# A change to a kernel

A Trainium2 kernel in raw Bass. Each change is traced through the code before it is run; then its result is given, and at the end why.

## The inputs

From the reference program:

~~~python
D_MODEL = 1024
BATCH = 1
SEQ = 128
DEPTH = 2
DEC_BATCH = 1
DEC_SEQ = 256
PAST_LEN = 128
GRID_W = 64
N_ATTN_LAYERS = (DEPTH + 1) // 2
N_FOURIER_LAYERS = DEPTH // 2
HEAD_DIM = 64
ATTN_WIDTH = D_MODEL // 2
N_HEADS = ATTN_WIDTH // HEAD_DIM
N_KV_HEADS = N_HEADS // 4
KV_GROUPS = N_HEADS // N_KV_HEADS
KV_WIDTH = N_KV_HEADS * HEAD_DIM
WINDOW = 128
Q_BLOCK = 128
POOL_WINDOWS = (2, 4, 8, 16)
POOL_GROUPS = len(POOL_WINDOWS)
POOL_WIDTH = D_MODEL // 2
POOL_GROUP_DIM = POOL_WIDTH // POOL_GROUPS
MIX_IN_A = ATTN_WIDTH + 2 * KV_WIDTH + POOL_WIDTH
MIX_OUT_A = ATTN_WIDTH + POOL_WIDTH
FOURIER_GROUPS = 4
FOURIER_WIDTH = D_MODEL
FOURIER_GROUP_DIM = FOURIER_WIDTH // FOURIER_GROUPS
N_EXPERT_GROUPS = 4
EXPERTS_PER_GROUP = 4
N_EXPERTS = N_EXPERT_GROUPS * EXPERTS_PER_GROUP
TOP_K = 2
D_EXPERT = D_MODEL // 2
ROPE_THETA = 10000.0
EPS = 1e-6
NEG = -1e30
kernel_name = "hybrid_dit_window_pool_fourier_hmoe_step"
~~~

The reference program's inputs, by name, type and shape:

~~~text
x_prompt: float32 [1, 128, 1024]
x_sample: float32 [1, 256, 1024]
cache_k: float32 [1, 1, 128, 2, 64]
cache_v: float32 [1, 1, 128, 2, 64]
c: float32 [1, 1024]
c_ctx: float32 [1024]
ada_w: float32 [2, 1024, 6144]
ada_b: float32 [2, 6144]
norm_mix: float32 [2, 1024]
norm_ffn: float32 [2, 1024]
a_w_in: float32 [1, 1024, 1280]
a_q_norm: float32 [1, 64]
a_k_norm: float32 [1, 64]
a_sink: float32 [1, 8]
pool_w: float32 [1, 4, 128, 128]
pool_scale: float32 [1, 512]
a_w_out: float32 [1, 1024, 1024]
f_w_in: float32 [1, 1024, 1024]
f_w_out: float32 [1, 1024, 1024]
router_g_w: float32 [2, 1024, 4]
router_g_b: float32 [2, 4]
router_e_w: float32 [2, 1024, 16]
router_e_b: float32 [2, 16]
moe_w1: float32 [2, 16, 1024, 512]
moe_w3: float32 [2, 16, 1024, 512]
moe_w2: float32 [2, 16, 512, 1024]
~~~

## The kernel

This version passes the check below. Parts that the changes do not touch are left out, as marked.

~~~python
from contextlib import ExitStack
import concourse.bass as bass
from concourse import mybir
import numpy as np
F32 = mybir.dt.float32
BF16 = mybir.dt.bfloat16
I32 = mybir.dt.int32
ALU = mybir.AluOpType
ACT = mybir.ActivationFunctionType
AX = mybir.AxisListType
P = 128
D = 1024
KT = D // P
L = 2
SEQ = 128
DEC = 256
TOK = SEQ + DEC
NT = TOK // P
# ... lines 19 to 25 left out
NPG = 4
# ... lines 27 to 34 left out
FG = 4
FD = D // FG
HALF = 512
BLK = 64
PAIRS = 2 * TOK
NPAIR = NE // 2
NOV = (PAIRS - NE) // BLK
NTHR = -(-TOK // BLK) - 1
EPS = 1e-6
GRID_W = 64
WINDOW = 128
LOWEST = -3.0e38
# ... lines 47 to 53 stand in the diff
MIX_GATE = [ADA.index((l, 4)) for l in range(L)]
LAST_GATE = [ADA.index((l, 10)) for l in range(L)]
def constant_columns():
    out = {}
    p = np.arange(P)
    out["ident"] = np.eye(P)
# ... lines 60 to 63 left out
    rows = {
        "iota": np.arange(2 * BLK),
        "eps": [EPS],
        "desc": np.arange(NG, 0, -1),
        "limit": BLK * np.arange(1, NTHR + 1),
        "tri": (np.arange(NE)[None, :] < np.arange(NE)[:, None]).astype(float).ravel(),
        "jrow": np.arange(NOV),
        "first": BLK * np.arange(NE),
        "shift": BLK * NE - BLK - BLK * np.arange(NE),
# ... lines 73 to 76 left out
def attention_columns():
# ... lines 78 to 93 left out
    def band(T, w):
        t = np.arange(T)
        lo, hi = np.clip(t - w // 2, 0, T), np.clip(t + w // 2, 0, T)
        s = np.arange(T)[:, None]
        m = ((s >= lo) & (s < hi)) / (hi - lo).astype(float) - np.eye(T)
# ... lines 99 to 101 left out
    out["band_lat"] = lat.reshape(NPG, 2, P, DEC).transpose(2, 0, 1, 3).reshape(P, -1)
    return out
FH = FD // 2
FEATURE_SLOTS = np.arange(FH)
FREQ_SLOTS = np.concatenate([np.arange(0, FH, 2), np.arange(1, FH, 2)])
def slot_order(slots):
    partners = np.where(slots == 0, FH, FD - slots)
    return np.concatenate([g * FD + np.concatenate([slots, partners]) for g in range(FG)])
def fourier_columns():
# ... lines 111 to 117 left out
    middle = np.cos(np.pi * FEATURE_SLOTS)[:, None] * FD ** -0.5
    of_differences = np.zeros((FH, FH // 2))
    of_differences[0, :] = FD ** -0.5
    out["sums"] = np.concatenate([middle, of_sums], 1)
# ... lines 122 to 139 left out
class Turns:
    def __init__(self, banks):
        self.banks, self.at, self.filled = banks, 0, 0
        self.emptied = {"act": 0, "dve": 0}
        self.last = {}
        self.of = {}
    def fill(self, key, who, bank=None):
        if bank is None:
            bank = self.banks[self.at % len(self.banks)]
            self.at += 1
        self.filled += 1
        before = None
        if bank in self.last:
            _, _, who0, k0, _ = self.of[self.last[bank]]
            assert k0 is not None
            before = (who0, k0)
        self.of[key] = [bank, self.filled, who, None, before]
        self.last[bank] = key
    def empty(self, key):
        who = self.of[key][2]
        self.emptied[who] += 1
        self.of[key][3] = self.emptied[who]
    def add(self, key, who, bank=None):
        self.fill(key, who, bank)
        self.empty(key)
    def all_free(self):
        self.at = 0
        self.last = {}
def plan():
    t = Turns(list(range(7)))
    marks = {}
    def ada_product(n):
        t.add(("ada", n), "act")
# ... lines 173 to 178 left out
    def ada(n0, n1):
        for n in range(n0, n1):
            ada_product(n)
            if n > n0:
                ada_read(n - 1)
        ada_read(n1 - 1)
# ... lines 185 to 189 left out
        for hh in range(2):
# ... lines 191 to 212 left out
    for n in range(3):
        ada_product(n)
        if n > 0:
            ada_read(n - 1)
    norm(0, 0, 1, step=t.fill)
    ada_product(3)
    ada_read(2)
    ada_read(3)
    for i in range(2):
        for q in range(2):
            t.empty(("norm", 0, i, q))
    norm(0, 2)
    for c in range(len(W_IN_COLS)):
        for i in range(NT):
            t.add(("z", c, i), "act" if i % 2 or c == 2 else "dve")
    for g in range(NPG):
        t.add(("pool", g), "act")
        if g > 0:
            t.add(("pooled", g - 1), "act")
    t.add(("pooled", NPG - 1), "act")
    ada(4, 7)
# ... lines 234 to 239 left out
    def values(i, half):
        for n in range(4 * half, 4 * half + 4):
            t.add(("PT", i, n), "act")
        if half:
            t.add(("oT", i), "dve", bank=7)
    scores(0, 0)
    scores(0, 1)
    ada(7, 9)
    scores(1, 0)
    ada_product(9)
# ... lines 250 to 252 left out
    ada_product(10)
# ... lines 254 to 256 left out
    ada(11, 13)
    values(1, 0)
    ada_product(13)
    scores(2, 1)
    ada_read(13)
    ada(14, 16)
    values(1, 1)
    ada_product(16)
    values(2, 0)
    ada_read(16)
    ada_product(17)
# ... lines 268 to 273 left out
    ada_product(20)
    norm(2, 0)
    ada_product(21)
    norm(2, 1, 2)
    ada_read(20)
# ... lines 279 to 290 stand in the diff
    return t.of, marks
def build(nc, x_prompt, x_sample, cache_k, cache_v, c, c_ctx, ada_w, ada_b, norm_mix, norm_ffn,
          a_w_in, a_q_norm, a_k_norm, a_sink, pool_w, pool_scale, a_w_out, f_w_in, f_w_out,
          router_g_w, router_g_b, router_e_w, router_e_b, moe_w1, moe_w3, moe_w2,
          const, att_const, four_const, y_prompt, y_sample, new_k, new_v):
    turn, marks = plan()
# ... lines 297 to 300 left out
    for n in W_IN_COLS:
# ... lines 302 to 320 left out
    R_MIX, R_FFN, R_CCTX, R_C, R_PS = 0, L * KT, 2 * L * KT, 2 * L * KT + KT, 2 * L * KT + 2 * KT
    N_ROWS = R_PS + NPG
    N_BROWS = L * 6 * KT
    ctx = ExitStack()
    with ctx:
        def sb(name, shape, dt=F32):
            return ctx.enter_context(nc.sbuf_tensor(name, shape, dt))
        def sem(name):
            return ctx.enter_context(nc.semaphore(name))
# ... lines 330 to 332 left out
        T = sb("T", [P, KT, TOK])
        Z = sb("Z", [P, 7424])
# ... lines 335 to 337 left out
        before_bf, ones_bf = (sb(f"{k}_bf", [P, P], BF16)[:, :] for k in ("before", "ones"))
# ... lines 339 to 345 left out
        cond = sb("cond", [P, KT, 32])
        mcol = sb("mcol", [P, L, 6, KT, 2])
        router_w = sb("router_w", [P, L, KT, 32])
# ... lines 349 to 352 left out
        pool_ws = sb("pool_ws", [P, NPG, P])
# ... lines 354 to 366 left out
        PC = sb("PC", [P, NH, P])
        pooled = PC[:, 0:6, :].rearrange("p a n -> p (a n)").rearrange("p (b n) -> p b n", b=2)
# ... lines 369 to 386 left out
        uT = hflat.rearrange("p (c n) -> p c n", c=KT)
        VW = 2 * FH + 1
# ... lines 389 to 396 left out
        xT = zone(2 * KT * B2).rearrange("p (b k s) -> p b k s", b=2, k=KT)
# ... lines 398 to 448 left out
        banks = [ctx.enter_context(nc.psum_tensor(f"bank{i}", [P, HALF], F32)) for i in range(8)]
        psU, psT = banks[0:2]
        psC = psU
        psX, psD, psK = banks[2:4], banks[4:6], banks[6:8]
        arrived = [sem(f"arrived{i}") for i in range(NS)]
        small_in = sem("small_in")
        params_in = sem("params_in")
        x_in = sem("x_in")
        special_in = sem("special_in")
        special_free = sem("special_free")
        full = sem("full")
        act_emptied = sem("act_emptied")
        dve_emptied = sem("dve_emptied")
        emptied = {"act": act_emptied, "dve": dve_emptied}
        cond_rows = sem("cond_rows")
        cols_ready = sem("cols_ready")
        zeroed = sem("zeroed")
        normed = sem("normed")
        affine_ready = sem("affine_ready")
        rms_ready = sem("rms_ready")
        qk_squares = sem("qk_squares")
        qk_sums = sem("qk_sums")
        qk_rms_ready = sem("qk_rms_ready")
        qk_ready = sem("qk_ready")
        kv_out_ready = sem("kv_out_ready")
        p_max = sem("p_max")
        p_exp = sem("p_exp")
        p_ready = sem("p_ready")
        pv_done = sem("pv_done")
        x_ready = sem("x_ready")
        g_shifted = sem("g_shifted")
# ... lines 480 to 485 stand in the diff
        kv_out_done = sem("kv_out_done")
        steps = ("sel_ready",
                 "weighted",
                 "gathered",
                 "x_cols",
# ... lines 491 to 501 left out
        pairs = [{k: sem(f"{k}_{l}") for k in steps} for l in range(L)]
        overs = [{k: sem(f"over_{k}_{l}") for k in steps + ("weights", "done")} for l in range(L)]
        block = ctx.enter_context(nc.Block())
        def last_use(n):
            for l in range(L):
                q = n - n_exp[l]
                if 0 <= q < 3 * NE:
                    p, m = q // 6, q % 6
                    if m < 4:
                        return pairs[l]["up_full"], 2 * p + m // 2 + 1
                    return pairs[l]["down_full"], p + 1
            for m in range(len(ADA)):
                if ada_at(m) == n:
                    return full, turn[("ada", m)][1]
            for first, keys in ((N_WIN, [("z", c, NT - 1) for c in range(len(W_IN_COLS))]),
                                (N_WOUT, [("out", 0, c, NT - 1) for c in range(2)]),
                                (N_FIN, [("uT", 4 * c + 3) for c in range(2)]),
                                (N_FOUT, [("out", 1, c, NT - 1) for c in range(2)])):
                if first <= n < first + len(keys):
                    return full, turn[keys[n - first]][1]
        def read_turn(n):
            return turn[("gate", n, 1) if ADA[n][1] in GATE_CHUNKS else ("adaT", n)]
        def stage_bank(key, e):
            bank, n, who, k, before = turn[key]
            taken[who] += 1
            assert k == taken[who], "an engine empties its banks in the plan's order"
            e.wait_ge(full, n)
            return banks[bank]
# ... lines 530 to 535 left out
        def _(sp):
            def weights(n, src):
                if n >= NS:
                    sp.wait_ge(*last_use(n - NS))
                w = src.shape[2]
                dst = ring[:, n % NS, 0:KT * w].rearrange("p (k n) -> p k n", k=KT)
                sp.dma_start(dst, src).then_inc(arrived[n % NS], 16)
            by_chunk = lambda a: a.rearrange("(k p) -> k p", p=P)
            for l in range(L):
                small_load(sp, rows[R_MIX + l * KT:R_MIX + (l + 1) * KT, :], by_chunk(norm_mix[l]), small_in)
                small_load(sp, rows[R_FFN + l * KT:R_FFN + (l + 1) * KT, :], by_chunk(norm_ffn[l]), small_in)
            small_load(sp, rows[R_CCTX:R_CCTX + KT, :], by_chunk(c_ctx), small_in)
            small_load(sp, rows[R_C:R_C + KT, :], by_chunk(c[0]), small_in)
            small_load(sp, rows[R_PS:R_PS + NPG, :], by_chunk(pool_scale[0]), small_in)
            small_load(sp, brows[:, :], ada_b.rearrange("l (k p) -> (l k) p", p=P), small_in)
# ... lines 551 to 556 stand in the diff
                    for n, src in enumerate(before1):
                        weights(N_MIX1 + n, src)
                def expert(e, k, w):
                    n = n0 + k
                    kk = KT if k < 4 else FC
                    dst = ring[:, n % NS, :].rearrange("p (k n) -> p k n", k=kk)
                    sp.dma_start(dst, w[l, bass.ds(e, 1), :, :].rearrange("a (k p) n -> p (a k) n", p=P))\
                      .then_inc(arrived[n % NS], 16)
                items = [(0, moe_w1), (0, moe_w3), (1, moe_w1), (1, moe_w3), (0, moe_w2), (1, moe_w2)]
                for k, (u, w) in enumerate(items):
                    sp.wait_ge(*last_use(n0 + k - NS))
                    expert(u, k, w)
                with sp.Fori(1, NPAIR - 1) as i:
                    for k, (u, w) in enumerate(items):
                        if k < 4:
                            sp.wait_ge(s["up_full"], i * 2 + (k // 2 - 1))
                        else:
                            sp.wait_ge(s["down_full"], i)
                        expert(i * 2 + u, k, w)
                for k, (u, w) in enumerate(items[:5]):
                    if k < 4:
                        sp.wait_ge(s["up_full"], 2 * (NPAIR - 1) + k // 2 - 1)
                    else:
                        sp.wait_ge(s["down_full"], NPAIR - 1)
# ... lines 581 to 583 left out
                sp.dma_start(dst[:, 0:FC // 2], src[:, 0:FC // 2]).then_inc(arrived[(n0 + 5) % NS], 16)
                sp.dma_start(dst[:, FC // 2:], src[:, FC // 2:]).then_inc(late_half, 16)
                sp.wait_ge(plan_ready, l + 1)
                blocks = sp.value_load(plan_i[0:1, NOV:NOV + 1], min_val=0, max_val=NOV)
                with sp.If(blocks > 0):
                    with sp.Fori(0, NOV) as j:
                        with sp.If(j < blocks):
                            sp.wait_ge(s["down_full"], NPAIR)
                            sp.wait_ge(o["done"], j + 1)
                            ex = sp.value_load(plan_i[0:1, bass.ds(j, 1)], min_val=0, max_val=NE - 1)
                            for m, w in enumerate((moe_w1, moe_w3, moe_w2)):
                                kk = KT if m < 2 else FC
                                dst = ring[:, m, :].rearrange("p (k n) -> p k n", k=kk)
                                sp.dma_start(dst, w[l, bass.ds(ex, 1), :, :].rearrange("a (k p) n -> p (a k) n", p=P))\
                                  .then_inc(o["weights"], 16)
                sp.wait_ge(o["done"], blocks + 1)
            for i in range(NT):
                sp.wait_ge(x_ready, 3 * NT + i + 1)
                dst = y_prompt[0] if i == 0 else y_sample[0, (i - 1) * P:i * P, :]
                sp.dma_start(dst, x[:, i, :]).then_inc(out_done, 16)
            sp.wait_ge(out_done, 16 * NT)
            sp.wait_ge(kv_out_done, 32)
        @block.gpsimd
        def _(gp):
            gp.memset(router_w[:, :, :, :], 0.0)
            gp.memset(cond[:, :, :], 0.0).then_inc(zeroed, 1)
            gp.wait_ge(kv_out_ready, 1)
            gp.dma_start(new_k[0, 0].rearrange("s h d -> s (h d)"), qk[:, 0, AW:QKW]).then_inc(kv_out_done, 16)
            gp.dma_start(new_v[0, 0].rearrange("s h d -> s (h d)"), z[:, 0, AW + KVW:AW + 2 * KVW]).then_inc(kv_out_done, 16)
            for l in range(L):
                last = turn[("tokens", l, NT - 1, 1)]
                gp.wait_ge(full, last[1])
# ... lines 616 to 623 stand in the diff
                small_load(act, router_w[:, l, :, NG:NG + NE], router_e_w[l].rearrange("(k p) n -> p k n", p=P), params_in)
                small_load(act, router_b[:, l, 0:NG], router_g_b[l:l + 1, :].to_broadcast([P, NG]), params_in)
                small_load(act, router_b[:, l, NG:], router_e_b[l:l + 1, :].to_broadcast([P, NE]), params_in)
            small_load(act, sink_in[:, :], a_sink[0:1, :].to_broadcast([P, NH]), params_in)
            small_load(act, qk_gain[:, 0, :], a_q_norm[0:1, :].to_broadcast([P, HD]), params_in)
            small_load(act, qk_gain[:, 1, :], a_k_norm[0:1, :].to_broadcast([P, HD]), params_in)
# ... lines 630 to 633 left out
            def emptied_inc(ins):
                ins.then_inc(act_emptied, 1)
            def rms(s, t):
# ... lines 637 to 639 left out
                act.drain()
                act.activation(stat[:, 1, t:t + 1], stat[:, 0, t:t + 1], ACT.Sqrt, scale=1.0 / D, bias=con("eps"))\
                   .then_inc(rms_ready, 1)
            def ada_product(n):
                b = stage_bank(("ada", n), act)
                if n >= 2:
                    act.wait_ge(full, read_turn(n - 2)[1])
                emptied_inc(act.activation(ada_row[:, n % 2, :], b[:, :], ACT.Copy))
            def ada_read(n):
                l, cc = ADA[n]
                if cc in GATE_CHUNKS:
                    s = 2 * l + (cc >= 10)
                    if s > 0:
                        act.wait_ge(x_ready, NT * s)
                    for k in range(2):
                        b = stage_bank(("gate", n, k), act)
                        emptied_inc(act.activation(gate_b[:, k, HALF * (cc % 2):HALF * (cc % 2 + 1)], b[:, :], ACT.Copy))
            def ada(n0, n1):
                for n in range(n0, n1):
                    ada_product(n)
                    if n > n0:
                        ada_read(n - 1)
                ada_read(n1 - 1)
            def affine(s, t):
                l, f = s // 2, s % 2
                act.wait_ge(affine_ready, s + 1)
                b = stage_bank(("norm", s, t, 0), act)
                c = min(t, 1)
                for k in range(4):
                    last = act.activation(T[:, k, t * P:(t + 1) * P], b[:, k * P:(k + 1) * P], ACT.Identity,
                                          scale=mcol[:, l, 3 * f + 1, k, c:c + 1], bias=mcol[:, l, 3 * f, k, c:c + 1])
                emptied_inc(last)
            def norm_ffn_act(l):
# ... lines 673 to 678 left out
                ada_product(LAST_GATE[l])
                affine(s, 2)
            def exps(i, half):
                act.wait_ge(p_max, 2 * i + half + 1)
                w = SEQ if i == 0 else TOK
# ... lines 684 to 688 left out
            def turned(i, half):
                w = SEQ if i == 0 else TOK
                for n in range(4 * half, 4 * half + 4):
                    b = stage_bank(("PT", i, n), act)
                    if NH * i + n >= 4:
                        act.wait_ge(pv_done, (NH * i + n) // 2 - 1)
# ... lines 695 to 704 stand in the diff
                if turn[("z", cc, i)][2] == "act":
                    b = stage_bank(("z", cc, i), act)
                    w, a = W_IN_COLS[cc], sum(W_IN_COLS[:cc])
                    emptied_inc(act.activation(z[:, i, a:a + w], b[:, 0:w], ACT.Copy))
            for cc in range(2):
                for i in range(NT):
                    z_copy(cc, i)
            act.wait_ge(dve_emptied, turn[("z", 1, 2)][3])
            act.wait_ge(act_emptied, turn[("z", 1, 1)][3])
# ... lines 714 to 718 left out
            for g in range(NPG + 1):
                if g < NPG:
                    b = stage_bank(("pool", g), act)
                    if g >= 2:
                        act.wait_ge(full, turn[("pooled", g - 2)][1])
                    emptied_inc(act.activation(pooled[:, g % 2, :], b[:, 0:TOK], ACT.Copy))
                if g > 0:
                    b = stage_bank(("pooled", g - 1), act)
                    emptied_inc(act.activation(T[:, 4 + g - 1, :], b[:, 0:TOK], ACT.Identity,
                                               scale=colv[:, R_PS + g - 1:R_PS + g]))
            ada(4, 7)
            for cc in range(NH // 2):
                b = stage_bank(("qT", cc), act)
                emptied_inc(act.activation(qT[:, cc, :], b[:, 0:TOK], ACT.Copy))
            b = stage_bank("kT", act)
            emptied_inc(act.activation(kT, b[:, 0:TOK + PAST], ACT.Copy))
            exps(0, 0)
            exps(0, 1)
            ada(7, 9)
            ada_product(9)
            turned(0, 0)
            exps(1, 0)
            ada_product(10)
            turned(0, 1)
            exps(1, 1)
            ada(11, 13)
            turned(1, 0)
            exps(2, 0)
            ada_product(13)
            ada(14, 16)
            turned(1, 1)
            exps(2, 1)
            ada_product(16)
            turned(2, 0)
            ada_product(17)
            turned(2, 1)
            def tokens(l, i):
                for hh in range(2):
                    b = stage_bank(("tokens", l, i, hh), act)
                    emptied_inc(act.activation(h[:, i, HALF * hh:HALF * (hh + 1)], b[:, :], ACT.Copy))
            def moe(l):
                def up_copy(s, e, u):
                    act.wait_ge(s["up_full"], e + 1)
                    act.activation(up_s[:, u, :], psU[:, :], ACT.Copy).then_inc(s["up_out"], 1)
                def silu(s, e):
                    act.wait_ge(s["mid_full"], e + 1)
                    mid = psT[:, :].rearrange("p (k s) -> p k s", k=FC)
                    act.activation(sil, mid[:, :, 0:BLK], ACT.Silu).then_inc(s["silu_out"], 1)
                def comb_copy(s, p, b, w):
                    act.wait_ge(s["comb_full"], p + 1)
                    act.activation(Cs[0:w, b, :], psC[0:w, 0:TOK], ACT.Copy).then_inc(s["comb_out"], 1)
                def down_copy(s, p, w):
                    act.wait_ge(s["down_full"], p + 1)
                    out = ys if s is pairs[l] else ys_over
                    for hh in range(2):
                        last = act.activation(out[0:w, HALF * hh:HALF * (hh + 1)], psD[hh][0:w, :], ACT.Copy)
                    last.then_inc(s["down_out"], 1)
                def pair(p, b):
                    for u in range(2):
                        up_copy(pairs[l], p * 2 + u, u)
# ... lines 779 to 784 stand in the diff
                act.wait_ge(plan_ready, l + 1)
                blocks = act.value_load(plan_i[0:1, NOV:NOV + 1], min_val=0, max_val=NOV)
                with act.If(blocks > 0):
                    with act.Fori(0, NOV) as j:
                        with act.If(j < blocks):
                            up_copy(overs[l], j, 0)
                            silu(overs[l], j)
                            comb_copy(overs[l], j, 0, BLK)
                            down_copy(overs[l], j, BLK)
            for l in range(L):
                if l == 1:
                    rms(2, 0)
                    ada_product(20)
# ... lines 798 to 800 left out
                    ada_product(21)
                    affine(2, 1)
                    affine(2, 2)
                    ada_read(20)
                    ada_read(21)
# ... lines 806 to 824 stand in the diff
                emptied_inc(act.activation(lrow, b[:, 0:TOK], ACT.Copy))
                tokens(l, 1)
                tokens(l, 2)
                n = LAST_GATE[l]
                ada_product(n + 1)
# ... lines 830 to 839 left out
        def _(dve):
            def settle():
                dve.drain()
            def emptied_inc(ins):
                ins.then_inc(dve_emptied, 1)
# ... lines 845 to 851 left out
            def affine(s, t):
                l, f = s // 2, s % 2
                b = stage_bank(("norm", s, t, 1), dve)
                c = min(t, 1)
                for k in range(4):
                    last = dve.tensor_scalar(T[:, 4 + k, t * P:(t + 1) * P], b[:, k * P:(k + 1) * P],
                                             mcol[:, l, 3 * f + 1, 4 + k, c:c + 1], mcol[:, l, 3 * f, 4 + k, c:c + 1],
                                             ALU.mult, ALU.add)
                emptied_inc(last)
            def ada_read(n):
                l, cc = ADA[n]
                if cc in GATE_CHUNKS:
                    return
                b = stage_bank(("adaT", n), dve)
                src = b[:, :].rearrange("p (s q r) -> p s r q", s=4, q=4)[:, :, 0:2, :]
                k0 = 4 * (cc % 2)
                emptied_inc(dve.tensor_reduce(mcol[:, l, cc // 2, k0:k0 + 4, :], src, AX.X, ALU.add))
                if cc in (3, 9):
                    f = cc // 6
                    settle()
                    bias = bcol[:, (6 * l + 3 * f) * KT:(6 * l + 3 * f + 2) * KT]
                    m = mcol[:, l, 3 * f:3 * f + 2].rearrange("p v k c -> p (v k) c")
                    dve.tensor_tensor(m, m, bias.unsqueeze(2).to_broadcast([P, 2 * KT, 2]), ALU.add)
                    settle()
                    r = (R_MIX, R_FFN)[f]
                    gain = colv[:, r + l * KT:r + (l + 1) * KT].unsqueeze(2).to_broadcast([P, KT, 2])
# ... lines 878 to 880 left out
            def ada(n0, n1):
                for n in range(n0, n1):
                    ada_read(n)
            def gated_add(l):
                dve.wait_ge(act_emptied, turn[("gate", MIX_GATE[l] + 1, 1)][3])
                for hh in range(2):
                    for i in range(NT):
                        b = stage_bank(("out", l, hh, i), dve)
                        cs = slice(HALF * hh, HALF * (hh + 1))
                        n = NT * hh + i
                        gated = scratch[:, HALF * (n % 2):HALF * (n % 2 + 1)]
                        emptied_inc(dve.tensor_tensor(gated, b[:, :], gate_b[:, min(i, 1), cs], ALU.mult))
# ... lines 893 to 929 left out
            def route(l):
# ... lines 931 to 980 left out
                one_hot(pairs[l], 2 * BLK)
# ... lines 982 to 998 left out
                dve.scalar_tensor_tensor(off, ovb, float(BLK), con("shift"), ALU.mult, ALU.add)
# ... lines 1000 to 1003 left out
                dve.tensor_scalar(off, off, -float(BLK * NE), 1.0 / (BLK * NE), ALU.add, ALU.mult)
# ... lines 1005 to 1018 left out
                weighted(pairs[l], 0, 2 * BLK)
            def moe(l):
                def gather_out(s, n, b, q, w):
                    dve.wait_ge(s["gathered"], n + 1)
                    dve.tensor_copy(xT[:, b, 4 * q:4 * q + 4, 0:w], psX[q][:, 0:4 * w].rearrange("p (k s) -> p k s", k=4))\
                       .then_inc(s["x_cols"], 1)
                def hidden(s, e, u):
                    dve.wait_ge(s["silu_out"], e + 1)
                    mid = psT[:, :].rearrange("p (k s) -> p k s", k=FC)
                    dve.tensor_tensor(aT[:, u], sil, mid[:, :, BLK:2 * BLK], ALU.mult).then_inc(s["act_cols"], 1)
# ... lines 1029 to 1039 left out
                def pair(s, p, b, first=False):
                    w = 2 * BLK
                    select(s, 1 - b, w, None if first else p)
                    gather_out(s, p * 2 + 2, 1 - b, 0, w)
                    hidden(s, p * 2, 0)
                    gather_out(s, p * 2 + 3, 1 - b, 1, w)
                    hidden(s, p * 2 + 1, 1)
# ... lines 1047 to 1055 stand in the diff
                    for b in range(2):
                        pair(s, i * 2 + b, b)
                pair(s, NPAIR - 2, 0)
                last = NPAIR - 1
                add_back(s, last - 1, 0, NT)
                hidden(s, last * 2, 0)
# ... lines 1062 to 1066 left out
                with dve.If(blocks > 0):
                    with dve.Fori(0, NOV) as j:
                        with dve.If(j < blocks):
                            select(o, 0, BLK)
                            for q in range(2):
                                gather_out(o, j * 2 + q, 0, q, BLK)
                            hidden(o, j, 0)
                            add_back(o, j)
                            dve.drain().then_inc(o["done"], 1)
                dve.drain().then_inc(sums_ready, 1)
                dve.wait_ge(act_emptied, turn[("gate", LAST_GATE[l] + 1, 1)][3])
# ... lines 1078 to 1083 left out
                for n in range(2 * NT):
# ... lines 1085 to 1090 left out
                    ins = dve.tensor_tensor(x[:, i, cs], x[:, i, cs], gated, ALU.add)
# ... lines 1092 to 1096 left out
            dve.tensor_copy(before_bf, con("before"))
            dve.tensor_copy(ones_bf, con("ones"))
            dve.memset(Ms[:, NT, :], 0.0)
            b = stage_bank("rows", dve)
# ... lines 1101 to 1103 left out
            for k, r in enumerate((R_CCTX, R_C)):
                last = dve.tensor_copy(cond[:, :, k], b[:, 2 * P + r:2 * P + r + KT])
            emptied_inc(last)
            for t in range(NT):
                norm(0, t)
            ada(0, 4)
            for t in range(NT):
                affine(0, t)
            for cc in range(len(W_IN_COLS)):
                for i in range(NT):
                    if turn[("z", cc, i)][2] == "dve":
                        b = stage_bank(("z", cc, i), dve)
                        w, a = W_IN_COLS[cc], sum(W_IN_COLS[:cc])
                        emptied_inc(dve.tensor_copy(z[:, i, a:a + w], b[:, 0:w]))
# ... lines 1118 to 1155 left out
            def scores(i, half):
                w = SEQ if i == 0 else TOK
                a, e = 4 * half, 4 * half + 4
                for n in range(a, e):
# ... lines 1160 to 1163 left out
                    else:
                        m = att("mask")[:, (i - 1) * TOK:i * TOK]
                        emptied_inc(dve.scalar_tensor_tensor(out, b[:, 0:w], HD ** -0.5, m, ALU.mult, ALU.add))
# ... lines 1167 to 1178 left out
            def normalize(i, half):
                w = SEQ if i == 0 else TOK
# ... lines 1181 to 1190 left out
            def attended(i):
                b = stage_bank(("oT", i), dve)
                emptied_inc(dve.tensor_copy(T[:, 0:4, i * P:(i + 1) * P], b[:, :].rearrange("p (c n) -> p c n", c=4)))
            scores(0, 0)
            scores(0, 1)
            ada(7, 9)
# ... lines 1197 to 1206 left out
            ada(11, 13)
# ... lines 1208 to 1210 left out
            ada(14, 16)
# ... lines 1212 to 1218 left out
            dve.drain().then_inc(special_free, 1)
# ... lines 1220 to 1225 left out
            def halves_apart(key, g, out, op0, op1):
                b = stage_bank((key, 2 * g), dve)
                dve.wait_ge(act_emptied, turn[(key, 2 * g + 1)][3])
                dve.tensor_tensor(out[:, 2 * g, :], b[:, 0:TOK], out[:, 2 * g + 1, :], op0)
                settle()
# ... lines 1231 to 1238 stand in the diff
            for g in range(FG):
                halves_apart("fT", g, T, ALU.subtract, ALU.add)
            gated_add(1)
            route(1)
            moe(1)
        @block.tensor
        def _(pe):
            def begin(key):
                bank, n, who, k, before = turn[key]
                if before is not None:
                    pe.wait_ge(emptied[before[0]], before[1])
                return banks[bank]
            def done_by(*keys):
                for key in keys:
                    pe.wait_ge(emptied[turn[key][2]], turn[key][3])
            def item(n, w=HALF):
                pe.wait_ge(arrived[n % NS], 16 * (n // NS + 1))
                return ring[:, n % NS, 0:KT * w].rearrange("p (k n) -> p k n", k=KT)
            def ada_product(n):
                l, cc = ADA[n]
                w = item(ada_at(n))
                b = begin(("ada", n))
                gate = cc in GATE_CHUNKS
                for k in range(KT):
                    q = k % 4
                    last = pe.matmul(b[32 * q:32 * q + 32, :], cond[:, k, :], w[:, k, :],
                                     start=(k < 4), stop=(k >= 4 and not gate), skip_group_check=True)
                if gate:
                    for q in range(4):
                        r = (l * ADA_C + cc) * 4 + q
                        last = pe.matmul(b[32 * q:32 * q + 32, q * P:(q + 1) * P],
                                         ident[0:N_BROWS, r:r + 1].to_broadcast([N_BROWS, 32]), brows[:, :],
                                         start=False, stop=True, skip_group_check=True)
                last.then_inc(full, 1)
            def ada_read(n):
                done_by(("ada", n))
                row = ada_row[:, n % 2, :]
                if ADA[n][1] in GATE_CHUNKS:
                    for k in range(2):
                        b = begin(("gate", n, k))
                        pe.matmul(b[:, :], con(f"spread{k}"), row, start=True, stop=True).then_inc(full, 1)
                else:
                    b = begin(("adaT", n))
                    for q in range(4):
                        last = pe.transpose(b[:, q * P:(q + 1) * P], row[:, q * P:(q + 1) * P], ident)
                    last.then_inc(full, 1)
            def ada(n0, n1):
                for n in range(n0, n1):
                    ada_product(n)
                    if n > n0:
                        ada_read(n - 1)
                ada_read(n1 - 1)
            def norm(s, *tiles):
                for t in tiles:
                    pe.wait_ge(normed, NT * s + t + 1)
                    for q in range(2):
                        b = begin(("norm", s, t, q))
# ... lines 1296 to 1298 left out
                        last.then_inc(full, 1)
            def normed_cols(s, t=NT - 1):
                done_by(("norm", s, t, 0), ("norm", s, t, 1))
            def project(l, n0):
                for hh in range(2):
# ... lines 1304 to 1310 stand in the diff
                            norm(2 * l + 1, 0)
                norm(2 * l + 1, 1)
                ada_product(LAST_GATE[l])
                norm(2 * l + 1, 2)
            def tokens(l, t):
                for hh in range(2):
                    b = begin(("tokens", l, t, hh))
                    for q in range(4):
                        last = pe.transpose(b[:, q * P:(q + 1) * P], T[:, 4 * hh + q, t * P:(t + 1) * P], ident)
                    last.then_inc(full, 1)
            def route(l):
                pe.wait_ge(params_in, loads[params_in])
                logits = begin(("logits", l))
                for t in range(NT):
                    if t == NT - 1:
                        tokens(l, 0)
                    normed_cols(2 * l + 1, t)
                    for k in range(KT):
                        q = k % 4
                        cs = slice(t * P, (t + 1) * P)
                        last = pe.matmul(logits[32 * q:32 * q + 32, cs], router_w[:, l, k, :], T[:, k, cs],
                                         start=(k < 4), stop=(k >= 4), skip_group_check=True)
                last.then_inc(full, 1)
                tokens(l, 1)
                done_by(("logits", l))
                b = begin(("router", l))
                for t in range(NT):
                    last = pe.transpose(b[:, t * P:(t + 1) * P], lrow[:, t * P:(t + 1) * P], ident)
                last.then_inc(full, 1)
                tokens(l, 2)
                n = LAST_GATE[l]
                ada_product(n + 1)
                ada_read(n)
                b = begin(("rank", l))
# ... lines 1345 to 1352 left out
                last.then_inc(full, 1)
                ada_read(n + 1)
            def moe(l):
                s, o = pairs[l], overs[l]
                n0 = n_exp[l]
                pe.wait_ge(act_emptied, marks[l]["act"])
                pe.wait_ge(dve_emptied, marks[l]["dve"])
                def gather(q, w, s):
                    for k in range(4):
                        for t in range(NT):
                            kk = 4 * q + k
                            last = pe.matmul(psX[q][:, k * w:(k + 1) * w], h[:, t, kk * P:(kk + 1) * P], Sel[:, t, 0:w],
                                             start=(t == 0), stop=(t == NT - 1))
                    last.then_inc(s["gathered"], 1)
                def up(s, b, s0, w1, w3):
                    for k in range(KT):
                        for q, w in enumerate((w1, w3)):
                            last = pe.matmul(psU[BLK * q:BLK * (q + 1), :], xT[:, b, k, s0:s0 + BLK], w[:, k, :],
                                             start=(k == 0), stop=(k == KT - 1), skip_group_check=True)
                    last.then_inc(s["up_full"], 1)
                def middle(s, u):
# ... lines 1374 to 1385 left out
                def back(s, n, b, w):
                    t, hh = n // 2, n % 2
# ... lines 1388 to 1392 left out
                def pair(i, p, b, first=False, last=False):
# ... lines 1394 to 1408 left out
                    for u in range(2):
                        if u == 0:
                            pe.wait_ge(s["x_cols"], p * 2 + 2)
# ... lines 1412 to 1419 left out
                        else:
                            if u == 0:
                                pe.wait_ge(s["sel_ready"], p + 2)
                                pe.wait_ge(s["x_cols"], p * 2 + 2)
# ... lines 1424 to 1454 left out
                with pe.If(blocks > 0):
# ... lines 1456 to 1458 left out
                    with pe.Fori(0, NOV) as j:
                        with pe.If(j < blocks):
# ... lines 1461 to 1463 left out
                            pe.wait_ge(o["x_cols"], j * 2 + 2)
# ... lines 1465 to 1493 left out
            pe.transpose(b[:, 2 * P:2 * P + N_ROWS], rows_silu[:, :], ident[0:N_ROWS, 0:N_ROWS]).then_inc(full, 1)
# ... lines 1495 to 1504 left out
            for cc in range(len(W_IN_COLS)):
                wd = W_IN_COLS[cc]
                w = item(N_WIN + cc, wd)
                for i in range(NT):
# ... lines 1509 to 1512 left out
                    last.then_inc(full, 1)
# ... lines 1514 to 1517 left out
            def pooled_map(g):
                done_by(("pool", g))
                b = begin(("pooled", g))
                pe.matmul(b[:, 0:TOK], pool_ws[:, g, :], pooled[:, g % 2, :], start=True, stop=True).then_inc(full, 1)
            for g in range(NPG):
# ... lines 1523 to 1528 left out
                last.then_inc(full, 1)
# ... lines 1530 to 1534 left out
            for cc in range(NH // 2):
                b = begin(("qT", cc))
                for i in range(NT):
                    last = pe.transpose(b[:, i * P:(i + 1) * P], qk[:, i, cc * P:(cc + 1) * P], ident)
                last.then_inc(full, 1)
            b = begin("kT")
            for i in range(NT):
                pe.transpose(b[:, i * P:(i + 1) * P], qk[:, i, AW:QKW], ident)
            pe.transpose(b[:, TOK:TOK + PAST], ckT_in[:, :], ident).then_inc(full, 1)
            done_by("kT")
            def scores(i, half):
                for n in range(4 * half, 4 * half + 4):
                    cc, kv = n // 2, n % 2
                    b = begin(("score", i, n))
                    rows_ = slice(HD * kv, HD * (kv + 1))
                    q = qT[rows_, cc, i * P:(i + 1) * P]
                    keys = kT[rows_, 0:SEQ] if i == 0 else kT[rows_, SEQ:TOK + PAST]
                    pe.matmul(b[:, 0:keys.shape[1]], q, keys, start=True, stop=True).then_inc(full, 1)
            def values(i, half):
                pe.wait_ge(p_ready, 2 * i + half + 1)
                keys = [0] if i == 0 else [1, 2, NT]
                ob = begin(("oT", i))
                def turn_head(n):
                    b = begin(("PT", i, n))
                    for k in range(len(keys)):
                        last = pe.transpose(b[:, k * P:(k + 1) * P], heads(i, n, n + 1)[:, 0, k * P:(k + 1) * P], ident)
                    last.then_inc(full, 1)
                def products(n):
                    done_by(("PT", i, n + 1))
# ... lines 1564 to 1576 left out
                if half:
                    pe.drain().then_inc(full, 1)
            scores(0, 0)
            scores(0, 1)
            ada(7, 9)
            scores(1, 0)
            ada_product(9)
# ... lines 1584 to 1586 left out
            ada_product(10)
# ... lines 1588 to 1590 left out
            ada(11, 13)
            values(1, 0)
            ada_product(13)
            scores(2, 1)
            ada_read(13)
            ada(14, 16)
            values(1, 1)
            ada_product(16)
            values(2, 0)
            ada_read(16)
# ... lines 1601 to 1607 stand in the diff
            ada_product(20)
            norm(2, 0)
            ada_product(21)
# ... lines 1611 to 1628 stand in the diff
                    pe.matmul(b[:, 1 + FH // 2:1 + FH], differences, four("odd"), start=False, stop=True, skip_group_check=True)
                    pe.matmul(b[:, 1 + FH:VW], differences, four("sines"), start=True, stop=True).then_inc(full, 1)
            done_by(("v", NT - 1, FG - 1), ("v", NT - 1, FG - 2))
            tl = four("time_lat").rearrange("p (s c t) -> p s c t", s=2, c=2)
            def along_tokens(out, g, a, e, part):
                pe.matmul(out[:, 0:SEQ], v[:, 0, g, a:e], four("time_ctx")[:, part * SEQ:(part + 1) * SEQ],
                          start=True, stop=True, skip_group_check=True)
                for q in range(2):
# ... lines 1637 to 1650 stand in the diff
NAMES = ["x_prompt", "x_sample", "cache_k", "cache_v", "c", "c_ctx", "ada_w", "ada_b", "norm_mix",
         "norm_ffn", "a_w_in", "a_q_norm", "a_k_norm", "a_sink", "pool_w", "pool_scale", "a_w_out",
         "f_w_in", "f_w_out", "router_g_w", "router_g_b", "router_e_w", "router_e_b", "moe_w1",
         "moe_w3", "moe_w2"]
def kernel(**inputs):
# ... lines 1656 to 1677 left out
~~~

## The check

Each version is built for the chip and then run in the instruction-level simulator with its race detector on. The run must end, and the outputs must be finite and agree with the reference within bounds. A version can fail by a data race, a semaphore race, a deadlock, NaN or inf, wrong values, a read of memory that it has not written, or a refusal by the build. The simulator fills memory that was never written with NaN and refuses most reads of bytes that still belong to an earlier tile.

## Change 1, to the kernel above

~~~diff
--- before.py
+++ after.py
@@ -47,7 +47,7 @@
 NS = 6
 SLOT = KT * HALF
 ADA_C = 6 * D // HALF
-W_IN_COLS = [512, 512, 256]
+W_IN_COLS = [256, 512, 512]
 ADA = [(0, n) for n in range(10)] + [(1, n) for n in (0, 1, 2, 3, 6, 7, 8, 9)] + [(0, 10), (0, 11)] + \
       [(1, n) for n in (4, 5, 10, 11)]
 GATE_CHUNKS = (4, 5, 10, 11)
@@ -279,12 +279,13 @@
     ada_read(21)
     for f in range(KT):
         t.add(("uT", f), "act" if f % 2 else "dve")
-    for i in range(NT):
-        for g in range(FG):
-            t.add(("v", i, g), "dve" if (i * FG + g) % 2 else "act")
+    for g in range(FG):
+        for i in range(NT):
+            t.add(("v", i, g), "dve" if (g * NT + i) % 2 else "act")
+    t.fill("fM", "act", bank=7)
     for f in range(KT):
         t.add(("fT", f), "act" if f % 2 else "dve")
-    t.add("fM", "act", bank=7)
+    t.empty("fM")
     project(1)
     route(1)
     marks[1] = dict(t.emptied)
@@ -480,6 +481,7 @@
         g_exp = sem("g_exp")
         ms_ready = sem("ms_ready")
         plan_ready = sem("plan_ready")
+        middle_out_done = sem("middle_out_done")
         sums_ready = sem("sums_ready")
         late_half = sem("late_half")
         out_done = sem("out_done")
@@ -551,6 +553,10 @@
             small_load(sp, cst[:, :], const, small_in)
             for n, src in enumerate(before0):
                 weights(n, src)
+                if n == 0:
+                    sp.dma_start(x[:, 0, :], x_prompt[0]).then_inc(x_in, 16)
+                if n == 1:
+                    sp.dma_start(x[:, 1:NT, :], x_sample[0].rearrange("(t p) n -> p t n", p=P)).then_inc(x_in, 16)
             for l in range(L):
                 n0, s, o = n_exp[l], pairs[l], overs[l]
                 if l == 1:
@@ -616,8 +622,6 @@
                 gp.memset(acc[:, :, :], 0.0).then_inc(zeroed, 1)
         @block.scalar
         def _(act):
-            act.dma_start(x[:, 0, :], x_prompt[0]).then_inc(x_in, 16)
-            act.dma_start(x[:, 1:NT, :], x_sample[0].rearrange("(t p) n -> p t n", p=P)).then_inc(x_in, 16)
             act.wait_ge(zeroed, 1)
             for l in range(L):
                 small_load(act, router_w[:, l, :, 0:NG], router_g_w[l].rearrange("(k p) n -> p k n", p=P), params_in)
@@ -695,10 +699,12 @@
                     emptied_inc(act.activation(PT[:, n % 4, 0:w], b[:, 0:w], ACT.Copy))
             act.wait_ge(small_in, loads[small_in])
             act.activation(rows_silu[:, :], rows[:, :], ACT.Silu).then_inc(cond_rows, 1)
+            ada_product(0)
             act.wait_ge(x_in, 32)
             for t in range(NT):
                 rms(0, t)
-            ada(0, 4)
+            ada_product(1)
+            ada(2, 4)
             for t in range(NT):
                 affine(0, t)
             def z_copy(cc, i):
@@ -779,6 +785,10 @@
                         silu(pairs[l], p * 2 + u)
                     comb_copy(pairs[l], p, b, 2 * BLK)
                     down_copy(pairs[l], p, 2 * BLK)
+                for q in range(2):
+                    act.wait_ge(pairs[l]["gathered"], q + 1)
+                    act.activation(xT[:, 0, 4 * q:4 * q + 4, :], psX[q][:, :].rearrange("p (k s) -> p k s", k=4), ACT.Copy)\
+                       .then_inc(pairs[l]["x_cols"], 1)
                 with act.Fori(0, NPAIR // 2) as i:
                     for b in range(2):
                         pair(i * 2 + b, b)
@@ -806,19 +816,24 @@
                     for g in range(FG):
                         b = stage_bank(("uT", 2 * g + 1), act)
                         emptied_inc(act.activation(uT[:, 2 * g + 1, :], b[:, 0:TOK], ACT.Copy))
-                    for i in range(NT):
-                        for g in range(FG):
+                    for g in range(FG):
+                        for i in range(NT):
                             if turn[("v", i, g)][2] == "act":
                                 b = stage_bank(("v", i, g), act)
                                 emptied_inc(act.activation(v[:, i, g, :], b[:, 0:VW], ACT.Copy))
+                    middle = banks[turn["fM"][0]]
+                    def middle_out(g):
+                        act.wait_ge(dve_emptied, turn[("fT", 2 * g)][3])
+                        return act.activation(T[0:1, 2 * g + 1, :], middle[32 * g:32 * g + 1, 0:TOK], ACT.Copy)\
+                                  .then_inc(middle_out_done, 1)
                     for g in range(FG):
                         b = stage_bank(("fT", 2 * g + 1), act)
                         emptied_inc(act.activation(T[:, 2 * g + 1, :], b[:, 0:TOK], ACT.Copy))
-                    middle = stage_bank("fM", act)
-                    for g in range(FG):
-                        act.wait_ge(dve_emptied, turn[("fT", 2 * g)][3])
-                        last = act.activation(T[0:1, 2 * g + 1, :], middle[32 * g:32 * g + 1, 0:TOK], ACT.Copy)
-                    emptied_inc(last)
+                        if g > 0:
+                            middle_out(g - 1)
+                    stage_bank("fM", act)
+                    middle_out(FG - 1)
+                    emptied_inc(act.drain())
                 norm_ffn_act(l)
                 tokens(l, 0)
                 b = stage_bank(("logits", l), act)
@@ -1047,9 +1062,8 @@
                     if not first:
                         add_back(s, p - 1)
                 s, o = pairs[l], overs[l]
-                for q in range(2):
-                    gather_out(s, q, 0, q, 2 * BLK)
                 dve.wait_ge(zeroed, l + 2)
+                dve.wait_ge(s["gathered"], 2)
                 pair(s, 0, 0, first=True)
                 pair(s, 1, 1)
                 with dve.Fori(1, NPAIR // 2 - 1) as i:
@@ -1231,8 +1245,8 @@
                 emptied_inc(dve.tensor_tensor(out[:, 2 * g + 1, :], b[:, 0:TOK], out[:, 2 * g + 1, :], op1))
             for g in range(FG):
                 halves_apart("uT", g, uT, ALU.add, ALU.subtract)
-            for i in range(NT):
-                for g in range(FG):
+            for g in range(FG):
+                for i in range(NT):
                     if turn[("v", i, g)][2] == "dve":
                         b = stage_bank(("v", i, g), dve)
                         emptied_inc(dve.tensor_copy(v[:, i, g, :], b[:, 0:VW]))
@@ -1304,7 +1318,14 @@
                     w = item(n0 + hh)
                     for i in range(NT):
                         b = begin(("out", l, hh, i))
+                        if l == 0 and hh == 0:
+                            done_by(("oT", i), ("pooled", NPG - 1))
+                        if l == 1 and (hh, i) == (0, 0):
+                            done_by(("fT", KT - 4))
+                            pe.wait_ge(middle_out_done, FG - 1)
                         for k in range(KT):
+                            if l == 1 and (hh, i, k) == (0, 0, KT - 2):
+                                done_by(("fT", KT - 2), "fM")
                             last = pe.matmul(b[:, :], T[:, k, i * P:(i + 1) * P], w[:, k, :], start=(k == 0), stop=(k == KT - 1))
                         last.then_inc(full, 1)
                         if (hh, i) == (1, 1):
@@ -1601,7 +1622,6 @@
             ada_product(17)
             values(2, 1)
             ada_read(17)
-            done_by(("oT", 2), ("pooled", NPG - 1))
             project(0, N_WOUT)
             route(0)
             moe(0)
@@ -1611,18 +1631,25 @@
             norm(2, 1, 2)
             ada_read(20)
             ada_read(21)
-            normed_cols(2)
             for cc in range(2):
                 w = item(N_FIN + cc)
                 for q in range(4):
                     b = begin(("uT", 4 * cc + q))
+                    if cc == 0 and q == 0:
+                        for t in range(NT):
+                            normed_cols(2, t)
+                            for k in range(KT):
+                                last = pe.matmul(b[:, t * P:(t + 1) * P], w[:, k, 0:P], T[:, k, t * P:(t + 1) * P],
+                                                 start=(k == 0), stop=(k == KT - 1))
+                        last.then_inc(full, 1)
+                        continue
                     for k in range(KT):
                         last = pe.matmul(b[:, 0:TOK], w[:, k, q * P:(q + 1) * P], T[:, k, :], start=(k == 0), stop=(k == KT - 1))
                     last.then_inc(full, 1)
             pe.wait_ge(special_in, 32)
-            done_by(("uT", KT - 2))
-            for i in range(NT):
-                for g in range(FG):
+            for g in range(FG):
+                done_by(("uT", 2 * g))
+                for i in range(NT):
                     b = begin(("v", i, g))
                     sums, differences = (uT[:, 2 * g + n, i * P:(i + 1) * P] for n in range(2))
                     pe.matmul(b[:, 0:FH + 1], sums, four("sums"), start=True, stop=False, skip_group_check=True)
@@ -1637,14 +1664,13 @@
                     last = pe.matmul(out[:, SEQ:TOK], v[:, 1 + q, g, a:e], tl[:, q, part, :],
                                      start=(q == 0), stop=(q == 1), skip_group_check=True)
                 return last
-            for g in range(FG):
-                along_tokens(begin(("fT", 2 * g)), g, 1, 1 + FH, 0).then_inc(full, 1)
-                along_tokens(begin(("fT", 2 * g + 1)), g, 1 + FH, VW, 1).then_inc(full, 1)
             b = begin("fM")
             for g in range(FG):
                 last = along_tokens(b[32 * g:32 * g + 1, :], g, 0, 1, 0)
             last.then_inc(full, 1)
-            done_by(("fT", KT - 2), "fM")
+            for g in range(FG):
+                along_tokens(begin(("fT", 2 * g)), g, 1, 1 + FH, 0).then_inc(full, 1)
+                along_tokens(begin(("fT", 2 * g + 1)), g, 1 + FH, VW, 1).then_inc(full, 1)
             project(1, N_FOUT)
             route(1)
             moe(1)
~~~

### Trace

1. Hunks in order.
- `W_IN_COLS` becomes [256, 512, 512]: z column pieces and the weight items N_WIN..N_WIN+2.
- plan: `("v", i, g)` turns go g-outer with parity `g * NT + i`. `fM` (bank 7) is filled before the fT turns and emptied after them.
- New semaphore `middle_out_done`.
- The x loads move from the scalar queue to the sync queue, between weight items 0, 1 and 2.
- act start: `ada_product(0)` precedes rms, then `ada_product(1)`, `ada(2, 4)`.
- moe on act: the first two xT gathers (psX[0], psX[1]) are copied by act, which increments `x_cols`. The DVE copies are replaced by a `gathered` wait of 2.
- act: v copies go g-outer. `middle_out(g)` is interleaved with the fT copies, and `fM` is emptied by a drain.
- DVE: v copies go g-outer.
- PE project: waits move inside the loops for l = 0 and l = 1.
- PE: the first uT goes per tile, v goes g-outer with `done_by(("uT", 2 * g))`, and fM goes before fT.

2. W_IN_COLS. Pieces are now z 0:256, 256:768, 768:1280. The act waits `turn[("z", 1, 2)]` on dve and `turn[("z", 1, 1)]` on act cover pieces 0 and 1, so columns 0:768. That holds q and k (0:640) and v (640:768). The pool columns 768:1280 fall wholly in piece 2. PE's wait before the pool matmuls is left out. Item width and `dst` both follow the source's width, and 8*512 elements fit a slot.

3. x loads. `x_in` still gets 16 + 16, and act waits 32. Items 0 and 1 are below NS = 6, so no ring wait precedes these loads. Nothing holds them back.

4. act start. Could act in `ada_product(0)` block the norm that PE needs? It needs full of ada 0, which needs `cond`; that comes from the rows bank and `rows_silu`, which act issues first. PE's product 0 needs no norm. `ada_read` of chunks 0 to 3 is empty on act, so the emptying order stays ada 0, 1, 2, 3, as in the plan. `ada_product(2)` waits for read 0, which PE issues after product 1. No cycle.

5. moe xT. act waits `gathered` q+1, reads a 512-column PSUM bank as fp32 and writes SBUF, legal for ScalarE. Can DVE's `x_cols` increments mix with act's? DVE's first gather_out waits `gathered` 3. The printed PE lines wait `x_cols` for `p * 2 + 2` = 2 alongside `sel_ready`, ahead of the following work; the gather line itself is left out. By the printed lines act's two increments come first. DVE's added wait of 2 and its `select` touch neither psX nor xT.

6. project, l = 0. For i = 0, 1, 2 at hh = 0, PE waits oT i and pooled 3, then reads T columns of tile i only. DVE may still be writing tile 2 while tile 0 is read; the ranges are disjoint. At hh = 1 all three waits have been passed.

7. project, l = 1. At (0,0) PE waits fT 4 on dve, which follows the second write of T for g = 0, 1, 2, and `middle_out_done` 3, which covers row 0 of T chunks 1, 3, 5. Products k = 0..5 read those chunks. At k = 6 it waits fT 6 and fM; the latter's increment is on `act.drain()` after `middle_out(3)`. Covered.

8. middle_out. It reads bank 7 before `stage_bank("fM", act)` for g = 0, 1, 2. Is full known? act has by then waited full for fT 2g+1, and fM's fill number is lower, with PE issuing it earlier. Closed. `middle_out(g-1)` waits dve fT 2(g-1), which needs act fT 2(g-1)+1, already emptied. No deadlock. The fM emptying is the last of act's here, matching `t.empty("fM")` after the loop.

9. uT and v start. The first uT turn runs three separate column groups in one bank, each with its own start. The next group's start clears bits over the bank, but the earlier groups are already finished, so their data stays. For v, `done_by(("uT", 2 * g))` is on DVE, whose halves_apart had waited for act's 2g+1, so both uT halves are ready.

10. v turns by hand, index g*3+i, odd to dve, even to act. Index 8 = (i 2, g 2) act; 9 = (0, 3) dve; 10 = (1, 3) act; 11 = (2, 3) dve. The unchanged line is `done_by(("v", NT - 1, FG - 1), ("v", NT - 1, FG - 2))`, that is (2, 3) = index 11 on dve and (2, 2) = index 8 on act. Under the old index i*4+g those were 11 and 10, the last of each engine. Now act's last copy, index 10, is `v[:, 1, 3, :]`, and it is past the awaited act count by one.

11. Does something else order it? After the done_by, PE runs fM: `begin("fM")` concerns bank 7, whose earlier user has nothing to do with v. For g = 3, q = 0, along_tokens reads `v[:, 1, 3, 0:1]`, written by act's index 10. DVE's index 11 waits only for PE's full, not for act. The fT begins would wait for reused banks: with seven banks the index 10 bank returns at sequence 17 (fT 5), after fM is issued. So no wait stands between act's write and this read. Engines run in parallel and meet only through semaphores, as the Trainium skill's architecture page states.

12. Other places: DVE and act v loops both follow the plan's g-outer order, so `stage_bank` counts agree. The defect is confined to the stale wait.

13. Weighing. The waits for x, T, fM and xT close on printed lines. The one uncovered access is PE's read of `v[:, 1, 3]` in fM against act's copy. It is unordered on every schedule, so the race detector should report it, even though the data may often land in time. An early read could also see unwritten or older bytes, but the missing order is the first fault. The forecast is a data race.

Verdict before the run: it fails with a data race (chance of passing: 4 in 100).

### Result

The version failed with a data race.

~~~text
RaceCondition: Single-core race (core 0)
READ(Z) without proper synchronization with prior op WRITE(Z) which is Activation instruction #256, but this READ is only synchronized with Activation instructions through #255.
Prior Instruction I-842 : ACT Activation wait:S[full]>=176 out=[dt.float32@Z_set+1799:[[7424, 128], [1, 257]]] in=[dt.float32@bank2_set:[[512, 128], [1, 257]], 0, 1, 0] func=ActivationFunctionType.Copy  update:S[act_emptied]++1
Current Instruction I-4333 :  PE Matmult out=[dt.float32@bank7_set+49280:[[512, 1], [1, 256]]] in=[dt.float32@special_set+577:[[3584, 128], [1, 256]], dt.float32@Z_set+1799:[[7424, 128], [1, 1]]] start_tensor_calc=True stop_tensor_calc=False tile_size=(128, 32) tile_position=(0, 96) 
~~~

## Trying a fix

Steps 10 and 11 found this fault. Offset 1799 in Z is 7 * 257, hence `v[:, 1, 3, 0]`. I-842 is act's copy #256; I-4333 is PE's `fM` product at `tile_position=(0, 96)`, covered only through #255. The wait must name act's last turn, `("v", NT - 2, FG - 1)`.

~~~diff
--- before.py
+++ after.py
@@ -1656,5 +1656,5 @@
                     pe.matmul(b[:, 1 + FH // 2:1 + FH], differences, four("odd"), start=False, stop=True, skip_group_check=True)
                     pe.matmul(b[:, 1 + FH:VW], differences, four("sines"), start=True, stop=True).then_inc(full, 1)
-            done_by(("v", NT - 1, FG - 1), ("v", NT - 1, FG - 2))
+            done_by(("v", NT - 1, FG - 1), ("v", NT - 2, FG - 1))
             tl = four("time_lat").rearrange("p (s c t) -> p s c t", s=2, c=2)
             def along_tokens(out, g, a, e, part):
~~~

The pair now names turns 11 on dve and 10 on act, the last `v` copy of each engine, so every earlier copy is counted as well. PE issued both products before the wait, so no cycle arises. No count or space changes. The remaining risk lies in code after `fM`, which the first fault may have hidden: the split waits in `project(1, N_FOUT)` and `x_cols` shared by act and DVE, where left-out PE lines matter. The printed orders close, so a pass is likely. Chance of passing: 90 in 100.

The patched version passed the check.

The run confirms that the new pair of keys orders the reads of `v`, and that no second fault stood behind the race in the simulator; the patched version was not run on a chip. The patch cures the fault: PE now waits for the copy that it reads. It gives up no part of the change and adds only the order needed. The split waits in `project` passed with the rest, but no run tested them alone.

## Why change 1 failed

The rule, from the message and the Trainium skill's architecture page, is that a cross-engine read must be ordered by a semaphore. A wait on an engine's count covers its copies only up to the awaited one.

Before the change the index was `i * FG + g`, so the two keys were the last copies of both engines, and that protected these reads. On a chip, PE could read old bytes there; not run.

The trace in hindsight. The forecast of a data race was right. Steps 10 and 11 decided it and hold.

Step 2 set aside PE's pool wait, and step 5 rested on left-out lines for the gather, for `select` and for the place of PE's `x_cols` waits. The patched version keeps those parts and passes, which settles those doubts for the simulator. Step 13 claimed too much in saying that the waits for xT close on printed lines, since step 5 had left the gather line out of what it could see.

To carry over. When a loop order and its engine parity change, recompute which item each engine finishes last, and check that every wait standing for "all copies done" covers those items, by naming them or something ordered after them.
